# A change to a kernel

A Trainium2 kernel in raw Bass. Each change is traced through the code before it is run; then its result is given, and at the end why.

## The inputs

From the reference program:

~~~python
D_MODEL = 2048
BATCH = 1
SEQ = 256
DEPTH = 2
CTX_LEN = 256
GRID_W = 64
EPS = 1e-6
POOL_WINDOWS = (2, 4, 8, 16)
POOL_W = D_MODEL // 2
POOL_GROUP = POOL_W // len(POOL_WINDOWS)
CONV_W = D_MODEL // 2
CONV_K = 3
EVEN_IN = 2 * POOL_W + 4 * CONV_W
HG_DK = 128
HG_HEADS = D_MODEL // HG_DK
HG_DV = D_MODEL // HG_HEADS
HG_K = HG_HEADS * HG_DK
HG_V = HG_HEADS * HG_DV
ODD_IN = 3 * HG_K + 2 * HG_V
CHUNK = 64
N_EVEN = (DEPTH + 1) // 2
N_ODD = DEPTH // 2
ROPE_THETA = 10000.0
ROPE_DIM = 64
Q_BLOCK = 128
NORM_EPS = 1e-6
NEG_INF = -1e30
DA_HEADS = 4
DA_QK_DIM = 64
DA_V_DIM = 128
DA_WIDTH = DA_HEADS * DA_V_DIM
DA_SUBLN_EPS = 1e-5
SW_HEADS = 16
SW_KV_HEADS = 2
SW_HEAD_DIM = 64
SW_WINDOW = 128
SW_WIDTH = SW_HEADS * SW_HEAD_DIM
SW_KV_WIDTH = SW_KV_HEADS * SW_HEAD_DIM
MLA_HEADS = 4
MLA_NOPE_DIM = 128
MLA_ROPE_DIM = 64
MLA_V_DIM = 128
MLA_Q_RANK = 512
MLA_KV_RANK = 512
MLA_WIDTH = MLA_HEADS * MLA_V_DIM
D_MIX = DA_WIDTH + SW_WIDTH + MLA_WIDTH
D_IN = 5952
def setup_inputs(seed=0):
    out = dict(first_inputs(seed))
    for name, value in second_inputs(seed + 1).items():
        if name != "x":
            out[name + "_2"] = value
    return out
def setup_inputs(seed=0):
    import zlib
    import numpy as np
    out = dict(_drawn_inputs(seed))
    spreads = {}
    factors = {'ev_conv_b': 8.0,
     'diff_subln_w_2': 10.553,
     'sink_logits_2': 27.149,
     'mla_q_norm_w_2': 8.0,
     'mla_kv_norm_w_2': 7.73}
    for name, (base, spread) in spreads.items():
        noise = np.random.default_rng([zlib.crc32(name.encode()), seed]).standard_normal(out[name].shape)
        drawn = base * np.exp(spread * noise) if base else spread * noise
        out[name] = __import__('jax').numpy.asarray(drawn.astype(out[name].dtype))
    for name, factor in factors.items():
        out[name] = (out[name] * factor).astype(out[name].dtype)
    return out
~~~

## The kernel

This version passes the check below. Parts that the changes do not touch are left out, as marked.

~~~python
import concourse.bass as bass
from concourse import mybir
from contextlib import ExitStack, contextmanager
import math
import numpy as np
F32 = mybir.dt.float32
F32R = mybir.dt.float32r
I32 = mybir.dt.int32
ACT = mybir.ActivationFunctionType
ALU = mybir.AluOpType
AX = mybir.AxisListType
P = 128
# ... lines 13 to 39 left out
for _t, _rows in enumerate(PARAM_ROWS):
    _at = 0
    for _name, _n in _rows:
        PCOL[_name] = _t * P + _at
# ... lines 44 to 48 left out
for _name, _n in CONSTS:
    CCOL[_name] = _at
# ... lines 51 to 67 left out
    put("reset", reset)
    put("invf", np.tile(np.power(np.float32(10000.0), -np.arange(0, 64, 2, dtype=np.float32) / np.float32(64)).astype(np.float32), (P, 1)))
    comb = np.zeros((P, 4), np.float32)
    comb[0, 0] = comb[2, 0] = comb[1, 1] = comb[3, 1] = 1.0
    put("comb", comb)
    lam = [0.8 - 0.6 * math.exp(-0.3 * l) for l in range(2)]
    put("eps", np.tile(np.array([EPS, 1e-5, *lam, *(1.0 - l for l in lam)], np.float32), (P, 1)))
    inv = np.zeros((4, TOK), np.float32)
    for g, w in enumerate(POOL_WINDOWS):
        def cnt(n):
            t = np.arange(n)
            return np.minimum(t + w // 2 - 1, n - 1) - np.maximum(t - w // 2, 0) + 1
        inv[g, :SEQ] = 1.0 / (cnt(SEQ // GRID_W)[:, None] * cnt(GRID_W)[None, :]).reshape(-1)
        inv[g, SEQ:] = 1.0 / cnt(SEQ)
    return c, inv
class Chain:
    def __init__(self, eng, sem):
        self.eng, self.sem, self.n, self.it, self.stride, self.base = eng, sem, 0, None, 0, 0
    def value(self):
        return self.n if self.it is None else self.it * self.stride + self.n
    def __call__(self, ins):
        self.n += 1
        ins.then_inc(self.sem, 1)
        return self
    def done(self):
        self.eng.wait_ge(self.sem, self.value())
    @contextmanager
    def loop(self, it, first, count, stride):
        start = self.n
        if isinstance(it, int):
            yield
            return
        self.it, self.stride = it, stride
        self.n = start - first * stride
        base = self.n
        yield
        assert self.n - base == stride, (self.sem, self.n - base)
        self.it = None
        self.n = start + count * stride
class Chunk:
    def __init__(self, start, raw, spl, arrived):
        self.start, self.raw, self.spl, self.arrived = start, raw, spl, arrived
    def half(self, h):
        return self.start + (h + 1)
class Stream:
    def __init__(self, phases):
        self.base, self.rawbase, self.loads = {}, {}, {}
        n, raw = RAW, [0] * RAW
        for name, times, loads in phases:
            assert len(loads) % RAW == 0
            self.base[name], self.rawbase[name], self.loads[name] = n, list(raw), loads
            n += times * len(loads)
            for c, l in enumerate(loads):
                raw[c % RAW] += 16 * l * times
    def chunk(self, name, it, c):
        loads = self.loads[name]
        slot = c % RAW
        per = 16 * sum(l for j, l in enumerate(loads) if j % RAW == slot)
        upto = 16 * sum(l for j, l in enumerate(loads[:c + 1]) if j % RAW == slot)
        return Chunk(it * (2 * len(loads)) + 2 * (self.base[name] + c), slot, (self.base[name] + c) % SPL,
                     it * per + (self.rawbase[name][slot] + upto))
ARENA = 14848
MS = 66
def half_tile(t, n):
    at = (t // 2) * 2 * BLK + (t % 2) * n
    return slice(at, at + n)
def flat_rows(ap):
    names = "abcd"[:len(ap.shape)]
    flat = ap.rearrange(f"{' '.join(names)} -> ({' '.join(names)})") if len(names) > 1 else ap
    return flat.rearrange("(r p) -> r p", p=P)
A_Q, A_K, A_V, A_G, B_Q, B_K, B_G, C_Q, C_KV, C_KR, C_G = 0, 512, 1024, 1536, 2048, 3072, 3328, 4352, 4864, 5376, 5440
BLOCKS = [("cq", 4), ("ckv", 4), ("kvr", 4), ("bq0", 4), ("uq_nope", 1), ("uq_rope", 1), ("ukv_k", 1), ("ukv_v", 1),
          ("bg0", 4), ("bq1", 4), ("bg1", 4), ("aq", 4), ("ak", 4), ("av", 4), ("ag", 4), ("cg", 4)]
COLUMN = {"cq": C_Q, "ckv": C_KV, "bq0": B_Q, "bq1": B_Q + 512, "bg0": B_G, "bg1": B_G + 512, "aq": A_Q, "ak": A_K,
          "av": A_V, "ag": A_G, "cg": C_G}
BNUM = {name: i for i, (name, _) in enumerate(BLOCKS)}
BLOCK_OF = [i for i, (_, n) in enumerate(BLOCKS) for _ in range(n)]
NPROJ = len(BLOCK_OF)
HYB_LOADS = [{"kvr": 4, "uq_nope": 4, "uq_rope": 4, "ukv_k": 4, "ukv_v": 4}.get(BLOCKS[b][0], 1) for b in BLOCK_OF] + [1] * 16
PAIRS = [("m", 0), ("m", 1)] + [("b", i) for i in range(8)] + [("a", i) for i in range(4)]
# ... lines 148 to 159 stand in the diff
YT = KT // 2
TWO_PI = 6.283185307179586
PI_HI = 6.28125
PI_MID = float(np.float32(TWO_PI - PI_HI))
PI_LO = TWO_PI - PI_HI - PI_MID
ROUND = 12582912.0
ACT_STEPS = 32
DVE_STEPS = 131
def first_block_and_hybrid(nc, a):
    ctx = ExitStack()
    with ctx:
        def sb(name, shape, dt=F32):
            return ctx.enter_context(nc.sbuf_tensor(name, shape, dt))
        def sem(name):
            return ctx.enter_context(nc.semaphore(name))
        raw = sb("raw", [P, RAW, 4 * BLK])
        wh = sb("wh", [P, SPL, 4 * BLK], F32R)
        wl = sb("wl", [P, SPL, 4 * BLK], F32R)
        hTh = sb("hTh", [P, KT, TOK], F32R)
        hTl = sb("hTl", [P, KT, TOK], F32R)
        cst = sb("cst", [P, NCONST])
        prm = sb("prm", [P, 4 * P])
        adaT = sb("adaT", [P, 96, 2])
        s4 = sb("s4", [P, P], F32R)
        dg = sb("dg", [P, 4, P])
        small = sb("small", [P, 512])
        arena = sb("arena", [P, ARENA])
        ps = ctx.enter_context(nc.psum_tensor("ps", [P, 8, BLK], F32))
        x_save = nc.dram_tensor("x_save", (SEQ, D), F32, kind="Internal").ap()
        def C(name, n=None):
            w = dict(CONSTS)[name] if n is None else n
            return cst[:, CCOL[name]:CCOL[name] + w]
        ident, ones = C("ident"), C("ones")
        eps = C("eps")[:, 0:1]
        def area(at, *dims):
            n = int(np.prod(dims))
            v = arena[:, at:at + n]
            if len(dims) == 2:
                v = v.rearrange("p (a b) -> p a b", a=dims[0])
            if len(dims) == 3:
                v = v.rearrange("p (a b c) -> p a b c", a=dims[0], b=dims[1])
            return v
        X4 = area(0, 4, D)
        Y0 = area(0, KT, TOK)
        S0 = 4 * D
        HB = area(S0, 4, TOK)
        V = area(S0, 2, FLAT)
        SA = area(S0 + 2 * FLAT, 2, FLAT)
        SB_ = area(S0 + 4 * FLAT, 2, FLAT)
        G2 = area(S0 + 6 * FLAT, 2, TOK)
        PO = area(S0 + 6 * FLAT + 2 * TOK, 2, TOK)
        INV = area(S0 + 6 * FLAT + 4 * TOK, TOK)
        PW = area(S0 + 6 * FLAT + 5 * TOK, 2, 256)
        AROW = dg[:, :, :].rearrange("p a b -> p (a b)")
        GE = PO
        CX, CB, CC = area(S0, TOK), area(S0 + TOK, TOK), area(S0 + 2 * TOK, TOK)
        CT = area(S0 + 3 * TOK, 2, SEQ)
        CG, CE = area(S0 + 4 * TOK, TOK), INV
        U = area(S0 + 5 * TOK, 2, SEQ + 2)
        GB0 = area(S0, 2, D)
        XR0 = area(S0 + 2 * D, 2, D // 2)
        Y1 = area(0, KT, SEQ)
        W1 = 2 * D
        X1 = area(W1, 2, D)
        Z, R, B = (area(W1 + 2 * TOK * i, 2, TOK) for i in range(3))
        QD, KI = (area(W1 + 6 * TOK + TOK * i, 2, SEQ) for i in range(2))
        W1b = W1 + 8 * TOK
        Q, SG, GH = (area(W1b + SEQ * i, SEQ) for i in range(3))
        IT, V1, KD = area(W1b + 768, TOK), area(W1b + 1280, 4, P), area(W1b + 1792, 4, P)
        ST = area(W1b + 2304, 2, 4 * P)
        SX = area(W1b + 3328, 2, P)
        SC = area(W1b + 3584, 2, 2 * P)
        OS, RH = area(W1b + 4096, SEQ), area(W1b + 4352, SEQ)
        DEC = small[:, 360:376].rearrange("p (d n) -> p d n", d=2)
        GB1 = area(W1b + 4608, 1, D)
        XR1 = area(2 * W1, 2, D // 2)
        pT, pO = ps[:, 4, :], ps[:, 7, 0:SEQ]
        ORDER = [[4, 5, 6, 7, 0, 1, 2, 3], [7, 6, 5, 4, 3, 2, 1, 0]]
        Yt = area(0, 2, D)
        XN = X1
# ... lines 240 to 322 left out
        s_45, s_67 = sem("banks45_read"), sem("banks67_read")
# ... lines 324 to 335 left out
        def _(sp):
# ... lines 337 to 347 left out
            for g in range(4):
                for i in range(12):
                    ch = st.chunk("pool", g, i)
                    if i in POOL_AT:
                        c = POOL_AT.index(i)
# ... lines 353 to 355 left out
                    else:
                        c = POOL_ADA.index(i)
# ... lines 358 to 387 left out
            with sp.Fori(0, 2) as L:
                for i in range(NPROJ):
                    name = BLOCKS[BLOCK_OF[i]][0]
                    c = i - BLOCK_OF.index(BLOCK_OF[i])
# ... lines 392 to 398 left out
                    else:
                        w, per, first, n = {"uq_nope": ("w_uq_2", 192, 0, 128), "uq_rope": ("w_uq_2", 192, 128, 64),
                                            "ukv_k": ("w_ukv_2", 256, 0, 128), "ukv_v": ("w_ukv_2", 256, 128, 128)}[name]
# ... lines 402 to 413 left out
        def _(act):
# ... lines 415 to 642 left out
            def hyb_layer(L):
# ... lines 644 to 646 left out
                save(XN, L * 4 + 8)
                inverse_rms(L * 2 + 5, 2)
                hyb_split(L, 0)
                hyb_split(L, 1)
                high_h(L + 2, HBN, SEQ, lambda k: hyb_split(L, {8: 2, 13: 3}[k]) if k in (8, 13) else None)
                for i, n in enumerate(("q1", "k1", "q2", "k2")):
                    act.dma_start(LQ[:, i, :], a[f"diff_lambda_{n}_2"][bass.ds(L, 1), :].rearrange("o n -> (o n)").partition_broadcast(P)).then_inc(s_lp, 16)
                act.dma_start(SUB, a["diff_subln_w_2"][bass.ds(L, 1), :].rearrange("o n -> (o n)").partition_broadcast(P)).then_inc(s_lp, 16)
                act.dma_start(SNK, a["sink_logits_2"][bass.ds(L, 1), :].rearrange("o n -> (o n)").partition_broadcast(P)).then_inc(s_lp, 16)
                act.wait_ge(s_save, L * 32 + 64)
                def read67(x):
                    return count(len(USE67), USE67.index(x) + 1)
                def done(i):
                    b = BLOCK_OF[i]
                    act.wait_ge(s_used, st.chunk("hyb", L, i).half(1))
                    return b, BLOCKS[b][0]
                def move(name, i):
                    b, _ = done(i)
                    if name in ("cq", "ckv"):
                        v = ("cq", "ckv").index(name)
                        dst = (SR, VC)[v]
                        for t in range(2):
                            step(nc.scalar.activation(dst[:, t, :], banks(b)[:, t, :], ACT.Square, accum_out=qss[:, 2 * v + t:2 * v + t + 1])).done()
                        nc.scalar.activation(dst, banks(b), ACT.Copy).then_inc(s_bm[b % 2], 1)
                        step(nc.scalar.activation(qrs[:, 2 * v:2 * v + 2], qss[:, 2 * v:2 * v + 2], ACT.Ln, scale=1.0 / 512, bias=eps)).done()
                        nc.scalar.activation(qrs[:, 2 * v:2 * v + 2], qrs[:, 2 * v:2 * v + 2], ACT.Exp, scale=-0.5).then_inc(s_qs, 1)
                    elif name in ("uq_nope", "ukv_k"):
                        dst = QN if name == "uq_nope" else KN
                        nc.scalar.activation(dst.rearrange("p (a b) c -> p a b c", a=2), banks(b).rearrange("p a (b c) -> p a b c", b=2),
                                             ACT.Copy).then_inc(s_bm[b % 2], 1)
                    elif name in ("ukv_v", "av"):
                        nc.scalar.activation(VC if name == "ukv_v" else AV, banks(b), ACT.Copy).then_inc(s_bm[b % 2], 1)
                    elif name[1] == "g":
                        if name != "cg":
                            act.wait_ge(s_tn, count(len(TURNS), TURNS.index({"bg0": "uq_rope", "bg1": "bq1", "ag": "ak"}[name]) + 1))
                        else:
                            before = BNUM["ag"]
                            act.wait_ge(s_bm[before % 2], count(len(BLOCKS) // 2, before // 2 + 1))
                        nc.scalar.activation(SR, banks(b), ACT.Exp, scale=-1.0).then_inc(s_gx, 1)
                def norm(name):
                    v = ("cq", "ckv").index(name)
                    for k in range(4):
                        act.wait_ge(s_qh, count(8, 4 * v + k + 1))
                        nc.scalar.activation(hTh[:, 4 * v + k, SEQ:TOK], HQ[:, k, :], ACT.Copy).then_inc(s_qhi, 1)
                def turn_move(name):
                    act.wait_ge(s_tn, count(len(TURNS), TURNS.index(name) + 1))
                    if name == "kvr":
                        nc.scalar.activation(KR, ps[:, 7, 0:SEQ], ACT.Copy)
                        src, dst = ps[:, 6, :].rearrange("p (a b) -> p a b", a=2), BK
                    elif name == "uq_rope":
                        src, dst = ps[:, 6, :].rearrange("p (a b) -> p a b", a=2), QR
                    else:
                        src = ps[:, 6:8, :].rearrange("p x (a b) -> p x a b", a=2)
                        dst = {"bq0": BQ[:, 0:4, :], "bq1": BQ[:, 4:8, :], "aq": AQ, "ak": AK}[name].rearrange("p (x a) b -> p x a b", x=2)
                    nc.scalar.activation(dst, src, ACT.Copy).then_inc(s_67, 1)
                def score(n):
                    act.wait_ge(s_nm, count(NPAIR, n + 1))
                    for q, seg in ((0, slice(0, 2 * P)), (1, slice(2 * P, 3 * P))):
                        for m in range(2):
                            at = 2 * q + m
                            ins = nc.scalar.activation(EX[:, m, seg], EX[:, m, seg], ACT.Exp, bias=NM[:, at:at + 1], accum_out=LS[:, at:at + 1])
                    if PAIRS[n][0] == "b":
                        ins = nc.scalar.activation(ES, ES, ACT.Exp)
                    ins.then_inc(s_e, 1)
                def flip(n):
                    act.wait_ge(s_fl, count(NPAIR, n + 1))
                    if n:
                        act.wait_ge(s_W, count(NPAIR, n))
                    k = 1 if PAIRS[n][0] == "a" else 2
                    nc.scalar.activation(PT[:, 0:k, :], ps[:, 6:6 + k, 0:3 * P], ACT.Copy).then_inc(s_67, 1)
                def weigh(n):
                    kind, h = PAIRS[n]
                    if kind == "a":
                        act.wait_ge(s_W, count(NPAIR, n + 1))
                        for q in range(2):
                            step(nc.scalar.activation(OJ[:, q, :], ps[:, 4, q * P:(q + 1) * P], ACT.Square, accum_out=oss[:, q:q + 1]))
                        step.done()
                        step(nc.scalar.activation(ors, oss, ACT.Ln, scale=1.0 / P, bias=C("eps")[:, 1:2])).done()
                        nc.scalar.activation(ors, ors, ACT.Exp, scale=-0.5).then_inc(s_os, 1)
                def after(i):
# ... lines 727 to 733 stand in the diff
                            turn_move(arg)
                        else:
                            {"score": score, "flip": flip, "weigh": weigh}[verb](int(arg))
                hyb_split(L, 4, (0,))
                for i in range(6, 2 * NPROJ):
                    if i + 3 < 2 * NPROJ:
                        hyb_split(L, (i + 3) // 2, ((i + 3) % 2,))
                    if i == 8:
                        act.wait_ge(s_lam, count(1, 1))
                        nc.scalar.activation(lamt[:, 0:2], lamt[:, 0:2], ACT.Exp).then_inc(s_lamx, 1)
                    after(i)
                hi(st.chunk("hyb", L, NPROJ))
                for g in range(YT):
                    act.wait_ge(s_yt, count(YT, g + 1))
                    nc.scalar.activation(hTh[:, 2 * g:2 * g + 2, 0:SEQ], ps[:, 4 + g % 4, :].rearrange("p (a b) -> p a b", a=2),
                                         ACT.Copy).then_inc(s_yth, 1)
                    if g == 3:
                        hi(st.chunk("hyb", L, NPROJ + 1))
                act.wait_ge(s_yt, count(YT, YT))
                act.dma_start(GBN[:, 0, :], a["post_norm_w_2"][bass.ds(L, 1), :].rearrange("o n -> (o n)").partition_broadcast(P)).then_inc(s_gl, 16)
                for u in range(2):
                    load_x(u, x_rows, XRN)
                for m in range(2, 16):
                    hi(st.chunk("hyb", L, NPROJ + m))
                    if m % 4 == 1 and m > 4:
                        act.wait_ge(s_used, st.chunk("hyb", L, NPROJ + m - 2).half(1))
                        y_squares(2, 2 * ((m // 4 - 1) % 2), m // 4 - 1, SQN)
                act.wait_ge(s_used, st.chunk("hyb", L, NPROJ + 15).half(1))
                y_squares(2, 2, 3, SQN)
                inverse_rms(L * 2 + 6, 2)
                residual(2, x_rows, XRN, L * 4 + 12)
            with act.Fori(0, 2) as L, step.loop(L, 0, 2, ACT_STEPS):
                hyb_layer(L)
        @block.tensor
        def _(pe):
            def three(out, w_h, w_l, x_h, x_l, first, last, weights_still=True):
                if weights_still:
                    nc.tensor.matmul(out, w_h, x_h, start=first, stop=False, skip_group_check=True)
                    nc.tensor.matmul(out, w_h, x_l, start=False, stop=False, skip_group_check=True)
                    return nc.tensor.matmul(out, w_l, x_h, start=False, stop=last, skip_group_check=True)
                nc.tensor.matmul(out, x_h, w_h, start=first, stop=False, skip_group_check=True)
                nc.tensor.matmul(out, x_h, w_l, start=False, stop=False, skip_group_check=True)
                return nc.tensor.matmul(out, x_l, w_h, start=False, stop=last, skip_group_check=True)
            pe.sem_inc(s_used, 2 * RAW)
            pe.wait_ge(s_cst, 16)
            pe.wait_ge(s_prow, 16 * sum(len(r) for r in PARAM_ROWS))
            for t, rows in enumerate(PARAM_ROWS):
                n = sum(x for _, x in rows)
                ins = nc.tensor.transpose(ps[:, 5, t * P:t * P + n], dg[0:n, t, :], ident[0:n, 0:n])
            ins.then_inc(s_prT, 1)
            def ada_sums(ch, c, b):
                if c == 0:
                    pe.wait_ge(s_arow, b)
                for t in range(4):
                    if t % 2 == 0:
                        pe.wait_ge(s_lo, ch.half(t // 2))
                    k = 4 * c + t
                    nc.tensor.matmul(psA, s4[:, 4 * k:4 * k + MS], wh[:, ch.spl, t * BLK:(t + 1) * BLK], start=(k == 0), stop=False,
                                     skip_group_check=True)
                    ins = nc.tensor.matmul(psA, s4[:, 4 * k:4 * k + MS], wl[:, ch.spl, t * BLK:(t + 1) * BLK], start=False,
                                           stop=(k == KT - 1), skip_group_check=True)
                    if t % 2:
                        ins.then_inc(s_used, 1)
            def ada_turn(b, row=AROW):
                pe.wait_ge(s_arow, b + 1)
                pe.wait_ge(s_adaT, b)
                for t in range(4):
                    ins = nc.tensor.matmul(psT[:, t, :], row[0:4, t * P:(t + 1) * P], C("comb")[0:4, 0:2],
                                           start=(t == 0), stop=(t == 3), skip_group_check=True)
                ins.then_inc(s_adaP, 1)
            def first_ada(b, before):
                for c in range(4):
                    ada_sums(st.chunk("ada", b, c), c, b + 1)
                    if c == 0 and before:
                        ada_turn(b, AROW0)
            pe.wait_ge(s_s4, 2)
            pe.wait_ge(s_prm, 1)
            first_ada(0, False)
            with pe.Fori(1, 8) as b:
                first_ada(b, True)
            ada_turn(8, AROW0)
            def turn(r, X, T, k):
# ... lines 816 to 823 left out
            def ahead(r, X, T, k, n=1):
                for j in range(4 + n * k, min(4 + n * (k + 1), KT)):
                    turn(r, X, T, j)
# ... lines 827 to 829 left out
            for k in range(4):
                turn(0, X4, 4, k)
# ... lines 832 to 852 left out
            for g in range(4):
# ... lines 854 to 856 left out
                for i in range(12):
                    ch = st.chunk("pool", g, i)
                    if i in POOL_AT:
                        proj4(ch, POOL_AT.index(i), g == 0 and i == 0)
# ... lines 861 to 863 left out
                    else:
                        n = POOL_ADA.index(i)
# ... lines 866 to 935 left out
            for k in range(4):
                turn(1, X4, 4, k)
# ... lines 938 to 1033 left out
            def hyb_layer(L):
                count = lambda total, n: L * total + n
                def free45(x):
                    n = USE45.index(x)
                    if n:
                        pe.wait_ge(s_45, count(len(USE45), n))
                def free67(x):
                    n = USE67.index(x)
                    if n:
                        pe.wait_ge(s_67, count(len(USE67), n))
                def project(i, half):
                    b = BLOCK_OF[i]
                    name = BLOCKS[b][0]
                    c = i - BLOCK_OF.index(b)
# ... lines 1048 to 1066 left out
                    elif name in ("uq_rope", "ukv_v"):
# ... lines 1068 to 1091 left out
                def norm(name):
                    v = ("cq", "ckv").index(name)
# ... lines 1094 to 1102 left out
                def turn_block(name):
                    free67("turn " + name)
                    pe.wait_ge(s_rr, count(len(TURNS), TURNS.index(name) + 1))
# ... lines 1106 to 1111 left out
                def turned(name):
                    pe.wait_ge(s_67, count(len(USE67), USE67.index("turn " + name) + 1))
# ... lines 1114 to 1116 left out
                def score(n):
                    kind, h = PAIRS[n]
                    free45(f"score {n}")
                    if kind == "m":
                        turned("uq_rope")
                        moved("ukv_v")
                        moved("ukv_k")
                    elif kind == "b":
                        turned("bq0" if h < 4 else "bq1")
                    else:
                        turned("ak")
# ... lines 1128 to 1146 left out
                def weigh(n):
                    kind, h = PAIRS[n]
                    free45(f"weigh {n}")
                    pe.wait_ge(s_67, count(len(USE67), USE67.index(f"flip {n}") + 1))
                    if kind == "a":
                        moved("av")
# ... lines 1153 to 1160 left out
                for k in range(4):
                    turn(L + 2, XN, 2, k)
                for i in range(2 * NPROJ):
                    project(i // 2, i % 2)
                    for what in AFTER.get(i, []):
                        verb, arg = what.split()
                        if verb == "norm":
                            norm(arg)
                        elif verb == "turn":
                            turn_block(arg)
                        elif verb != "move":
                            {"score": score, "flip": flip, "weigh": weigh}[verb](int(arg))
                def turn_y(g):
                    if g == 6:
                        moved("cg")
# ... lines 1176 to 1187 left out
                pe.wait_ge(s_45, count(len(USE45), len(USE45)))
                pe.wait_ge(s_67, count(len(USE67), len(USE67)))
                moved("ag")
                for g in range(4):
                    turn_y(g)
                for n in range(4):
                    if n == 1:
                        moved("cg")
# ... lines 1196 to 1201 left out
        def _(dve):
# ... lines 1203 to 1616 left out
            def hyb_layer(L):
# ... lines 1618 to 1649 left out
                def move(name, i):
                    b = BNUM[name]
                    dve.wait_ge(s_used, st.chunk("hyb", L, i).half(1))
                    if name in ("cq", "ckv"):
                        v = ("cq", "ckv").index(name)
                        dve.wait_ge(s_qs, count(2, v + 1))
                        for t in range(2):
                            ins = nc.vector.tensor_scalar(DQ[:, 2 * v + t, :], ident, qrs[:, 2 * v + t:2 * v + t + 1], None, ALU.mult)
                        ins.then_inc(s_qd, 1)
                    elif name == "kvr":
                        dve.wait_ge(s_qn, count(2, 2))
                        kv = banks(b)[:, :, 0:320].rearrange("p t (h d) -> p t h d", d=64)
                        ks = KS.rearrange("p t (h r d) -> p t h r d", h=3, r=2)
                        step(rope(kv[:, :, 0:2], ks[:, :, 0:2, 0], 2)).done()
                        step(rope(kv[:, :, 4:5], ks[:, :, 2:3, 0], 1)).done()
                        nc.vector.tensor_copy(BV, banks(b)[:, :, P:2 * P]).then_inc(s_bm[b % 2], 1)
                        for t in range(2):
                            ins = nc.vector.tensor_copy(ks[:, t, :, 1], ks[:, t, :, 0])
                        ins.then_inc(s_rr, 1)
                    elif name in ("bq0", "bq1", "aq", "ak", "uq_rope"):
                        heads = 4 if name == "uq_rope" else 8
                        at = TURNS.index(name)
                        dve.wait_ge(s_tn, count(len(TURNS), at))
                        if name in ("bq1", "aq"):
                            gate = BNUM["bg0" if name == "bq1" else "bg1"]
                            dve.wait_ge(s_bm[gate % 2], count(len(BLOCKS) // 2, gate // 2 + 1))
                        v = lambda x: x[:, :, 0:64 * heads].rearrange("p t (h d) -> p t h d", d=64)
                        ins = rope(v(banks(b)), v(SR), heads)
                        step(ins).done()
                        dve.sem_inc(s_bm[b % 2], 1)
                        dve.sem_inc(s_rr, 1)
                    elif name[1] == "g":
                        g = ("bg0", "bg1", "ag", "cg").index(name)
                        dve.wait_ge(s_gx, count(4, g + 1))
                        col = {"bg0": 512, "bg1": 1024, "ag": 0, "cg": 1536}[name]
                        y = Yt[:, :, col:col + BLK]
                        step(nc.vector.tensor_scalar(SR, SR, 1.0, None, ALU.add)).done()
                        step(nc.vector.reciprocal(SR, SR)).done()
                        if name[0] == "b":
                            nc.vector.tensor_tensor(y, banks(b), SR, ALU.mult).then_inc(s_bm[b % 2], 1)
                        else:
                            dve.wait_ge(s_45, count(len(USE45), USE45.index("weigh 11" if name == "ag" else "weigh 1") + 1))
                            n = 2 * P if name == "ag" else BLK
                            step(nc.vector.tensor_tensor(SR, banks(b), SR, ALU.mult)).done()
                            if n < BLK:
                                step(nc.vector.tensor_copy(y[:, :, n:], SR[:, :, n:]))
                            nc.vector.tensor_tensor(y[:, :, 0:n], y[:, :, 0:n], SR[:, :, 0:n], ALU.mult).then_inc(s_bm[b % 2], 1)
                def norm(name):
                    v = ("cq", "ckv").index(name)
                    w = PCOL["mla_q_norm_w_2"] if v == 0 else PCOL["mla_kv_norm_w_2"]
                    dve.wait_ge(s_qn, count(2, v + 1))
                    if v:
                        dve.wait_ge(s_qlo, count(8, 4))
                    for k in range(4):
                        ins = nc.vector.tensor_scalar(HQ[:, k, :], ps[:, 4 + k // 2, (k % 2) * SEQ:(k % 2 + 1) * SEQ],
                                                      prm[:, bass.ds(L * 4 + (w + k), 1)], None, ALU.mult)
                        ins.then_inc(s_qh, 1)
                    dve.wait_ge(s_qh, count(8, 4 * v + 4))
                    dve.sem_inc(s_45, 1)
                    for k in range(4):
                        dve.wait_ge(s_qhi, count(8, 4 * v + k + 1))
                        nc.vector.tensor_tensor(hTl[:, 4 * v + k, SEQ:TOK], HQ[:, k, :], hTh[:, 4 * v + k, SEQ:TOK].bitcast(F32),
                                                ALU.subtract).then_inc(s_qlo, 1)
                def score(n):
                    kind, h = PAIRS[n]
                    scale = 192 ** -0.5 if kind == "m" else 64 ** -0.5
                    dve.wait_ge(s_S, count(NPAIR, n + 1))
                    if n:
                        dve.wait_ge(s_fl, count(NPAIR, n))
                    mask = C("band") if kind == "b" else C("causal")
                    step(nc.vector.scalar_tensor_tensor(out=EX[:, :, 0:2 * P], in0=ps[:, 4:6, 0:2 * P], scalar=scale,
                                                        in1=mask.unsqueeze(1).broadcast_to([P, 2, 2 * P]), op0=ALU.mult, op1=ALU.add))
                    nc.vector.scalar_tensor_tensor(out=EX[:, :, 2 * P:3 * P], in0=ps[:, 4:6, 2 * P:3 * P], scalar=scale,
                                                   in1=C("causal")[:, P:2 * P].unsqueeze(1).broadcast_to([P, 2, P]),
                                                   op0=ALU.mult, op1=ALU.add).then_inc(s_45, 1)
                    dve.wait_ge(s_45, count(len(USE45), USE45.index(f"score {n}") + 1))
                    step(nc.vector.tensor_reduce(NM[:, 0:2], EX[:, :, 0:2 * P], AX.X, ALU.max, negate=True))
                    ins = nc.vector.tensor_reduce(NM[:, 2:4], EX[:, :, 2 * P:3 * P], AX.X, ALU.max, negate=True)
                    if kind == "b":
                        step(ins).done()
                        v = lambda x: x.rearrange("p (q m) -> p q m", q=2)
                        two = lambda x: x[:, 2 * h:2 * h + 2].unsqueeze(1).broadcast_to([P, 2, 2])
                        step(nc.vector.tensor_tensor(v(NM), v(NM), two(NSK), ALU.min)).done()
                        ins = nc.vector.tensor_tensor(v(ES), v(NM), two(SNK), ALU.add)
                    ins.then_inc(s_nm, 1)
# ... lines 1735 to 1740 stand in the diff
                    if kind == "a":
                        step(ins).done()
                        step(nc.vector.tensor_scalar(LN, RL.rearrange("p (q m) -> p q m", q=2)[:, :, 1], NL, None, ALU.mult)).done()
                        for q, seg in ((0, slice(0, 2 * P)), (1, slice(2 * P, 3 * P))):
                            step(nc.vector.tensor_scalar(EX[:, 1, seg], EX[:, 1, seg], LN[:, q:q + 1], None, ALU.mult))
                        step.done()
                        for q, seg in ((0, slice(0, 2 * P)), (1, slice(2 * P, 3 * P))):
                            ins = nc.vector.scalar_tensor_tensor(out=EX[:, 0, seg], in0=EX[:, 0, seg], scalar=RL[:, 2 * q:2 * q + 1],
                                                                 in1=EX[:, 1, seg], op0=ALU.mult, op1=ALU.add)
                    ins.then_inc(s_p, 1)
                def moved(name):
                    b = BNUM[name]
                    dve.wait_ge(s_bm[b % 2], count(len(BLOCKS) // 2, b // 2 + 1))
                def weigh(n):
                    kind, h = PAIRS[n]
                    if kind == "b":
                        moved("bg0" if h < 4 else "bg1")
                    if kind == "a" and h >= 2:
                        moved("ag")
                    dve.wait_ge(s_W, count(NPAIR, n + 1))
                    if kind == "a":
                        dve.wait_ge(s_os, count(4, h + 1))
                        for q in range(2):
                            y = Yt[:, 1 - q, h * P:(h + 1) * P]
                            dst = y if h < 2 else OJ[:, q, :]
                            ins = nc.vector.scalar_tensor_tensor(out=dst, in0=ps[:, 4, q * P:(q + 1) * P], scalar=ors[:, q:q + 1], in1=SUB,
                                                                 op0=ALU.mult, op1=ALU.mult)
                            if h >= 2:
                                step(ins).done()
                                ins = nc.vector.tensor_tensor(y, OJ[:, q, :], y, ALU.mult)
                        ins.then_inc(s_45, 1)
                        return
                    for m in range(2):
                        for q in range(2):
                            r = RL[:, 2 * q + m:2 * q + m + 1]
                            if kind == "m":
                                y = Yt[:, 1 - q, 1536 + (2 * h + m) * P:1536 + (2 * h + m + 1) * P]
                                ins = nc.vector.tensor_scalar(y, ps[:, 4 + m, q * P:(q + 1) * P], r, None, ALU.mult)
                            else:
                                y = Yt[:, 1 - q, 512 + (2 * h + m) * 64:512 + (2 * h + m + 1) * 64]
                                ins = nc.vector.scalar_tensor_tensor(out=y, in0=ps[:, 4 + m, q * P:q * P + 64], scalar=r, in1=y,
                                                                     op0=ALU.mult, op1=ALU.mult)
                    ins.then_inc(s_45, 1)
                def after(i):
# ... lines 1785 to 1791 stand in the diff
                            {"score": score, "flip": flip, "weigh": weigh}[verb](int(arg))
                split(4, (0,))
                for i in range(6, 2 * NPROJ - 1):
                    if i + 3 < 2 * NPROJ:
                        split((i + 3) // 2, ((i + 3) % 2,))
                    if i == 8:
                        lambdas()
                    after(i)
                def low_turned(g):
                    dve.wait_ge(s_yth, count(YT, g + 1))
                    nc.vector.tensor_tensor(hTl[:, 2 * g:2 * g + 2, 0:SEQ], ps[:, 4 + g % 4, :].rearrange("p (a b) -> p a b", a=2),
                                            hTh[:, 2 * g:2 * g + 2, 0:SEQ].bitcast(F32), ALU.subtract).then_inc(s_ytl, 1)
                lo(st.chunk("hyb", L, NPROJ))
                for g in range(4):
                    low_turned(g)
                lo(st.chunk("hyb", L, NPROJ + 1))
                for g in range(4, 6):
                    low_turned(g)
                after(2 * NPROJ - 1)
                for g in range(6, YT):
                    low_turned(g)
                dve.wait_ge(s_gl, L * 16 + 16)
                for m in range(2, 18):
                    if m < 16:
                        lo(st.chunk("hyb", L, NPROJ + m))
                    if m % 4 == 1:
                        n = m // 4 - 1
                        dve.wait_ge(s_used, st.chunk("hyb", L, NPROJ + 4 * n + 3).half(1))
                        scale_y(2, 2 * (n % 2), n, XN, GBN, L * 9 + 26)
                dve.wait_ge(s_oe, L * 4 + 12)
                add_squares(2, 4, L * 9 + 34)
                residual_add(2, L * 2 + 6, L * 4 + 12, XN, XRN)
            with dve.Fori(0, 2) as L, step.loop(L, 0, 2, DVE_STEPS):
                hyb_layer(L)
_SHAPES = ["consts", "inv"]
_INS = ["x", "c", "ctx", "c_ctx", "ada_w", "ada_b", "pre_g", "post_g", "ev_w_in", "ev_pool_w", "ev_pool_scale",
        "ev_conv_w", "ev_conv_b", "ev_w_out", "od_w_in", "od_onorm_g", "od_w_out", "lb_logits", "positions_2",
        "pre_norm_w_2", "post_norm_w_2", "w_in_2", "diff_lambda_q1_2", "diff_lambda_k1_2", "diff_lambda_q2_2",
        "diff_lambda_k2_2", "diff_subln_w_2", "sink_logits_2", "mla_q_norm_w_2", "mla_kv_norm_w_2", "w_uq_2",
        "w_ukv_2", "w_out_2"]
def kernel(**inputs):
    import numpy as _np
    import concourse.bacc as _bacc
    from concourse import mybir as _mybir
    from concourse.bass_utils import run_bass_kernel_spmd as _run
    nc = _bacc.Bacc("TRN2", target_bir_lowering=False, num_devices=1)
    arrays, a = {}, {}
    consts, inv = shape_constants()
    given = {name: _np.ascontiguousarray(inputs[name]) for name in _INS}
    given["consts"], given["inv"] = consts, _np.ascontiguousarray(_np.broadcast_to(inv[:, None, :], (4, P, TOK)))
    for name, v in given.items():
        arrays[f"in_{name}_dram"] = v
        a[name] = nc.dram_tensor(f"in_{name}_dram", v.shape, _mybir.dt.from_np(v.dtype), kind="ExternalInput").ap()
    a["out"] = nc.dram_tensor("out_0_dram", (1, SEQ, D), F32, kind="ExternalOutput").ap()
    first_block_and_hybrid(nc, a)
    r = _run(nc, [arrays], core_ids=[0])
    return r.results[0]["out_0_dram"]
~~~

## The check

Each version is built for the chip and then run in the instruction-level simulator with its race detector on. The run must end, and the outputs must be finite and agree with the reference within bounds. A version can fail by a data race, a semaphore race, a deadlock, NaN or inf, wrong values, a read of memory that it has not written, or a refusal by the build. The simulator fills memory that was never written with NaN and refuses most reads of bytes that still belong to an earlier tile. The race detector takes semaphore waits and drains, with what follows from them, as order. Queue order serves between TensorE's matmuls and transposes, except in the row-tile case below; on another engine it does not order a compute instruction's write after an earlier compute instruction's read, whatever the distance. It also counts as data races, when nothing orders them, two engines on one PSUM bank and 32-partition quadrant, reads included; two matmuls from different row tiles of one tiling mode into one bank and quadrant; and two Pool instructions in which different Q7 cores both read or both write the same 16 partitions, the cores being counted from each operand's start partition. A wait on an engine's compute instruction covers its earlier compute instructions. Most reads of SBUF or PSUM bytes last written under another tensor's name are refused, padding included.

## Change 1, to the kernel above

~~~diff
--- before.py
+++ after.py
@@ -148,12 +148,13 @@
 NPAIR = len(PAIRS)
 AFTER = {7: ["move cq"], 11: ["norm cq"], 15: ["move ckv"], 19: ["norm ckv"], 23: ["move kvr"], 25: ["turn kvr"],
          31: ["move bq0"], 33: ["turn bq0", "move uq_nope"], 35: ["move uq_rope"], 37: ["turn uq_rope", "move ukv_k"],
-         39: ["move ukv_v"], 47: ["move bg0"], 55: ["move bq1"], 58: ["turn bq1"], 63: ["move bg1"], 71: ["move aq"],
-         74: ["turn aq"], 79: ["move ak"], 83: ["turn ak"], 87: ["move av"], 95: ["move ag"], 103: ["move cg"]}
+         39: ["move ukv_v"], 59: ["turn bq1"], 75: ["turn aq"], 83: ["turn ak"], 103: ["move cg"]}
 for _n in range(NPAIR):
     _at = 41 + 4 * _n + (4 if PAIRS[_n][0] == "a" else 0)
     for _what, _h in (("score", _at), ("flip", _at + 3), ("weigh", _at + 5)):
         AFTER.setdefault(_h, []).append(f"{_what} {_n}")
+for _h, _name in ((48, "bg0"), (56, "bq1"), (64, "bg1"), (72, "aq"), (80, "ak"), (88, "av"), (96, "ag")):
+    AFTER.setdefault(_h, []).append(f"move {_name}")
 USE45 = [x for i in sorted(AFTER) for x in AFTER[i] if x.split()[0] in ("norm", "score", "weigh")]
 USE67 = [x for i in sorted(AFTER) for x in AFTER[i] if x.split()[0] in ("turn", "flip")]
 TURNS = [x.split()[1] for i in sorted(AFTER) for x in AFTER[i] if x.startswith("turn")]
@@ -727,7 +728,7 @@
                     for what in AFTER.get(i, []):
                         verb, arg = what.split()
                         if verb == "move":
-                            move(arg, i // 2)
+                            move(arg, (i - 1) // 2)
                         elif verb == "norm":
                             norm(arg)
                         elif verb == "turn":
@@ -1735,6 +1736,8 @@
                 def flip(n):
                     kind, h = PAIRS[n]
                     dve.wait_ge(s_e, count(NPAIR, n + 1))
+                    if n:
+                        dve.wait_ge(s_45, count(len(USE45), USE45.index(f"weigh {n - 1}") + 1))
                     if kind == "b":
                         step(nc.vector.tensor_tensor(LS, LS, ES, ALU.add)).done()
                     ins = nc.vector.reciprocal(RL, LS)
@@ -1785,7 +1788,7 @@
                     for what in AFTER.get(i, []):
                         verb, arg = what.split()
                         if verb == "move":
-                            move(arg, i // 2)
+                            move(arg, (i - 1) // 2)
                         elif verb == "norm":
                             norm(arg)
                         elif verb != "turn":
~~~

### Trace

1. Hunks in order.
   - `AFTER`: seven moves go from odd keys 47, 55, 63, 71, 79, 87, 95 to 48, 56, 64, 72, 80, 88, 96. `turn bq1` goes 58→59 and `turn aq` 74→75. The moves are appended after the pair loop. This touches SR, AV, Yt, PSUM projection banks, `s_bm`, `s_gx`, `s_rr`, `USE45`, `USE67` and `TURNS`.
   - ACT `after`: the chunk argument becomes `(i - 1) // 2`.
   - DVE `flip`: a new wait on `s_45` for `weigh {n-1}`.
   - DVE `after`: the chunk argument becomes `(i - 1) // 2`.

2. Indices. Old 47//2 = 23, the last chunk of bg0 (20 to 23); new (48-1)//2 = 23. bq1 gives 27, bg1 31, aq 35, ak 39, av 43, ag 47. The odd keys that stay are unchanged: 7→3, 35→17, 103→51. Each move still waits for its block's last half.

3. Hand-run of the keys. For n<10, score is at 41+4n, flip at 44+4n, weigh at 46+4n; from n=10 each is 4 later. Thus 48 = [flip 1, move bg0], 56 = [flip 3, move bq1], 64 = [flip 5, move bg1], 72 = [flip 7, move aq], 80 = [flip 9, move ak], 88 = [flip 10, move av], 96 = [flip 12, move ag]. Every move stands after a flip.

4. Do the counted lists change? `USE67` has flip 3 (56), turn bq1 (59), flip 4 (60), and flip 7 (72), turn aq (75), flip 8 (76): the same order as before. `USE45` holds no moves or turns, so it is unchanged. `TURNS` is unchanged. The same lists serve all engines, so the counts agree.

5. Can PE starve for a bank? With alternating `b % 2`, bg0's banks are next needed by bg1, chunk 28, i=56; its move is at 48. bq1 moves at 56, aq needs its banks at 64. bg1 64/72, aq 72/80, ak 80/88, av 88/96. Each move has eight halves of slack and needs only PE work up to its own key: at 48 flip 1 needs `s_fl` or `s_e`, produced at 48 and 45. The splits run to i+3 before `after(i)`, as earlier. No cycle appears. The exact PE bank wait in `project` is left out.

6. Is SR still safe? bg0's Exp waits for turn uq_rope (37). bq1's rope waits `s_bm` of bg0, whose increment is on the last SR reader. Turn bq1 at 59 waits `s_rr`, incremented after the rope's `.done()` at 56. bg1's Exp at 64 waits `s_tn` for bq1. aq (72) waits for bg1's move; ak (80) waits `s_tn` for aq, turned at 75; ag (96) waits for ak, turned at 83; cg waits `s_bm` of ag. Closed at every handover.

7. Consumers. PE score 6 (65) waits `turned("bq1")`, issued at 59; score 10 (85) waits for ak, turned at 83. PE weigh 10 (90) waits `moved("av")`, and ACT copies AV at 88. DVE weigh 2 (54) follows bg0, weigh 6 (66) follows bg1 at 64, and weigh 12 (98) follows ag at 96, each with `moved(...)`. Move ag waits for `weigh 11`, DVE's own step at 94. In order.

8. Swapped weigh 3 and turn bq1 on PE: weigh 3 waits flip 3 in `s_67`; the turn waits the same count through `free67`. Flip 4 then waits for the turn's copy, which ACT makes at 59. ACT flip 4 waits `s_W` for weigh 3 (58). No reversal. Weigh 7 and aq match.

9. The new wait: flip 1 waits for weigh 0. `USE45` begins norm cq, norm ckv, score 0, score 1, weigh 0, so the value is 5 and DVE has issued all five increments by key 46. For n=10 weigh 9 is at 82 and the flip at 88; for n=13 weigh 12 is at 98 and the flip at 100. All `s_45` increments printed are DVE's, in order, so the wait cannot hang or be met otherwise. It orders the `RL` rewrite after weigh n-1's reads, which a move between weigh and flip could formerly help order. Queue order alone would not do.

10. Other small tiles. LS: ACT score n waits `s_nm`, later than DVE's flip n-1. NM and ES: DVE flip waited `s_e`. EX: DVE score waits `s_fl`. A rope now runs while RL and PT are live; its scratch is in left-out lines, and no printed line shows an alias. OJ: PE weigh 13 waits through weigh 12 by `free45`.

11. `s_bm` is incremented by both ACT and DVE, yet each block's move waits `s_used` of a block that follows its predecessor's release, so the increments stay ordered. Moves keep their step counts and the new wait adds none, so 32 and 131 still hold.

12. Nothing found fails. The riskiest access is the `RL` write in flip after weigh n-1's reads, closed by the added `s_45` wait; next is SR reuse, closed by the `s_tn` and `s_bm` waits. The forecast is a pass, with the residual risk in the unseen rope scratch and PE waits.

Verdict before the run: it passes the check (chance of passing: 88 in 100).

### Result

The version passed the check.

## Why change 1 passed

A near version failed with a data race:

~~~text
RaceCondition: Single-core race (core 0)
WRITE(small) without proper synchronization with prior op READ(small) which is DVE instruction #1915, but this WRITE is only synchronized with DVE instructions through #1913.
Prior Instruction I-13124 : DVE TensorScalarPtr wait:S[weighed]>=R[DVE_tmp_13078] out=[dt.float32@arena_set+3584:[[14848, 128], [1, 128]]] in=[dt.float32@ps_set+2048:[[4096, 128], [1, 128]], dt.float32@small_set+292:[[512, 128], [1, 1]]] op0=AluOpType.mult reverse0=False op1=AluOpType.bypass reverse1=False apply_transpose=False is_tensor_scalar_addr=False is_scalar_tensor_tensor=False is_tensor_tensor_scan=False negate_second_output=False 
[cut]
~~~

From that version to this one:

~~~diff
--- before.py
+++ after.py
@@ -1737,4 +1737,6 @@
                     kind, h = PAIRS[n]
                     dve.wait_ge(s_e, count(NPAIR, n + 1))
+                    if n:
+                        dve.wait_ge(s_45, count(len(USE45), USE45.index(f"weigh {n - 1}") + 1))
                     if kind == "b":
                         step(nc.vector.tensor_tensor(LS, LS, ES, ALU.add)).done()
~~~

The weak point is `nc.vector.reciprocal(RL, LS)` in DVE `flip 1`. `weigh 0` reads `RL` as its scalar just before. The old `AFTER` put `move bg0` at 47, between `weigh 0` (46) and `flip 1` (48), and its `step(...).done()` waits covered those reads. The change puts the move after `flip 1`. `s_e` for pair 1 follows `s_nm` of `score 1` (45), so it covers nothing of `weigh 0`.

The added `s_45` wait on `weigh {n - 1}` restores the order, because the last instruction of `weigh 0` increments `s_45`. The near version lacked only that wait. Its message names a read of `small_set+292`, with output at `arena_set+3584` and input at `ps_set+2048`. That is `weigh 0` with m=0, q=0: 2048+1536 = 3584 in `Yt`, and bank 4. The writer is cut off; it is likely the reciprocal of `flip 1`.

The other flips have other cover. In "b" flips the LS add and its `.done()` precede the reciprocal. "a" weighs do not read `RL`, and `score 10` (85) waits after `weigh 9` (82). The deciding rule is the check's: queue order on DVE does not order a write after an earlier read. The message shows it applied.

On a chip. No chip run of this version is shown, and a pass in the simulator leaves that open.

The trace in hindsight. The forecast was right. Step 9 decided it: it tied the new wait to the `RL` rewrite and to the move that used to stand between `weigh` and `flip`. It did not narrow the danger to `flip 1`, the only flip left without other cover. One number is false: step 7 says "weigh 6 (66)"; 46 + 4·6 gives 70, and bg1's move at 64 still precedes it. The pass settles, for the simulator, the doubts about rope scratch (step 10) and PE's bank wait (step 5), both of which rested on left-out lines. Step 11's ordering of `s_bm` increments also leaned on PE waits not printed.

To carry over. When a block is moved across another on one engine, list the completion waits it carried and check whether a later overwrite of a small scalar tile relied on them to follow an earlier read.
